# A change to a kernel

A Trainium2 kernel in Tile. Each change is traced through the code before it is run; then its result is given, and at the end why.

## The inputs

From the reference program:

~~~python
D_MODEL = 1024
BATCH = 1
SEQ = 512
DEPTH = 1
SB_HEADS = 16
SB_HEAD_DIM = 64
SB_WIDTH = SB_HEADS * SB_HEAD_DIM
RET_HEADS = 4
RET_QK_DIM = 256
RET_V_DIM = 2 * RET_QK_DIM
RET_QK_WIDTH = RET_HEADS * RET_QK_DIM
RET_V_WIDTH = RET_HEADS * RET_V_DIM
N_BRANCH = 2
BLOCK = 128
D_FF = -(-8 * D_MODEL // (3 * 256)) * 256
ROPE_BASE = 10000.0
EPS = 1e-6
N_MOD = 6
IN_SPLITS = (SB_WIDTH, 2 * SB_WIDTH, 3 * SB_WIDTH,
             3 * SB_WIDTH + RET_QK_WIDTH,
             3 * SB_WIDTH + 2 * RET_QK_WIDTH,
             3 * SB_WIDTH + 2 * RET_QK_WIDTH + RET_V_WIDTH,
             3 * SB_WIDTH + 2 * RET_QK_WIDTH + 2 * RET_V_WIDTH)
IN_WIDTH = 3 * SB_WIDTH + 2 * RET_QK_WIDTH + 2 * RET_V_WIDTH + N_BRANCH * D_MODEL
MEM_LEN = 256
MIX_WIDTH = D_MODEL
GDN_HEADS = 4
GDN_HEAD_DIM = 128
GDN_WIDTH = GDN_HEADS * GDN_HEAD_DIM
CFM_WIDTH = MIX_WIDTH - GDN_WIDTH
GDN_SHORT_CONV = 4
CHUNK = 64
CFM_KERNEL = 31
XATTN_HEADS = 4
D_FF_2 = 2816
FFN_CONV = 3
def setup_inputs(seed=0):
    out = dict(first_inputs(seed))
    for name, value in second_inputs(seed + 1).items():
        if name != "x":
            out[name + "_2"] = value
    return out
def setup_inputs(seed=0):
    import zlib
    import numpy as np
    out = dict(_drawn_inputs(seed))
    spreads = {}
    factors = {'g_norm1': 3.233,
     'b_branch': 8.0,
     'g_norm2': 3.221,
     'cfm_ln_b_2': 4.643,
     'ffn_conv_b_2': 3.966,
     'cfm_dw_b_2': 2.728}
    for name, (base, spread) in spreads.items():
        noise = np.random.default_rng([zlib.crc32(name.encode()), seed]).standard_normal(out[name].shape)
        drawn = base * np.exp(spread * noise) if base else spread * noise
        out[name] = jnp.asarray(drawn.astype(out[name].dtype))
    for name, factor in factors.items():
        out[name] = (out[name] * factor).astype(out[name].dtype)
    return out
~~~

## The kernel

This version passes the check below. Parts that the changes do not touch are left out, as marked.

~~~python
from contextlib import ExitStack
import numpy as np
import concourse.bass as bass
import concourse.tile as tile
from concourse import mybir
F32 = mybir.dt.float32
F32R = mybir.dt.float32r
AF = mybir.ActivationFunctionType
ALU = mybir.AluOpType
PSUM = bass.MemoryType.PSUM
T = 512
D = 1024
EPS = 1e-6
SB_SCALE = 64 ** -0.5
_PCOLS = [
    ("c", 8), ("b_ada", 48), ("g1", 8), ("bbr", 16), ("g2", 8), ("gf", 8), ("gmem", 8), ("ng", 48),
    ("gcw", 48), ("gng", 1), ("cw", 124), ("cb", 4), ("lng", 4), ("lnb", 4), ("fcw", 132), ("fcb", 44),
    ("dtb", 4), ("alog", 4),
]
_POFF = {}
_n = 0
for _name, _w in _PCOLS:
    _POFF[_name] = _n
    _n += _w
NPAR = _n
# ... lines 26 to 32 left out
def build(tc, I, out, stop=None, dbg=None):
    with ExitStack() as ctx:
        try:
            _build(ctx, tc, I, out, stop, dbg)
        except Stop:
            pass
def _build(ctx, tc, I, out, stop, dbg):
    nc = tc.nc
    V, A, G, PE, SY = nc.vector, nc.scalar, nc.gpsimd, nc.tensor, nc.sync
    class Phase:
        def __init__(self, name, bufs):
            self.cm = tc.tile_pool(name=name, bufs=bufs, reuse_waits="tile")
            self.pool, self.open = self.cm.__enter__(), True
            ctx.callback(self.close)
        def close(self):
            if self.open:
                self.open = False
                self.cm.__exit__(None, None, None)
    def dump(name, parts):
        if dbg is not None:
            dbg(name, parts)
    def stage(name):
        if stop == name:
            raise Stop()
    if True:
        con = ctx.enter_context(tc.tile_pool(name="con", bufs=1))
        wp = ctx.enter_context(tc.tile_pool(name="wp", bufs=3))
        ap_ = ctx.enter_context(tc.tile_pool(name="ap", bufs=1))
        xp = ctx.enter_context(tc.tile_pool(name="xp", bufs=1))
        dr = ctx.enter_context(tc.tile_pool(name="dr", bufs=1, space=bass.MemoryType.DRAM))
        sm = ctx.enter_context(tc.tile_pool(name="sm", bufs=2))
        pacc = ctx.enter_context(tc.tile_pool(name="pacc", bufs=4, space=PSUM))
        pw = ctx.enter_context(tc.tile_pool(name="pw", bufs=4, space=PSUM))
        def acc():
            return pacc.tile([128, 512], F32, tag="acc", name="acc")
        def ws():
            return pw.tile([128, 512], F32, tag="w", name="w")
        pv = con.tile([128, NPAR], F32, name="pv")
        SY.dma_start(pv, I["pv"])
        idn = con.tile([128, 128], F32, name="idn")
        SY.dma_start(idn, I["cst"][:, 0:128])
        ones = con.tile([128, 128], F32, name="ones")
        G.memset(ones, 1.0)
        mhalf = con.tile([128, 16], F32, name="mhalf")
        G.memset(mhalf, -0.5)
        def par(name, i=0, n=1):
            o = _POFF[name] + i
            return pv[:, o:o + n]
        def f32(t):
            return t.bitcast(F32)
        def atile(j, lo):
            n = f"a{'l' if lo else 'h'}{j}"
            return ap_.tile([128, 512], F32R, tag=n, name=n)
        def xtile(j):
            return xp.tile([128, 512], F32, tag=f"x{j}", name=f"x{j}")
        def split(hi, lo, src, scale=None):
            if scale is None:
                A.activation(hi, src, AF.Copy)
                V.tensor_tensor(lo, src, f32(hi), ALU.subtract)
            else:
                if isinstance(scale, float):
                    A.activation(hi, src, AF.Copy, scale=scale)
                else:
                    A.activation(hi, src, AF.Identity, scale=scale)
                V.scalar_tensor_tensor(lo, src, scale, f32(hi), ALU.mult, ALU.subtract)
        lo_eng = [V]
        def piece(W, c, k0, nk):
            raw = wp.tile([128, 1024], F32, tag="raw", name="raw")
            n = nk * 256
            SY.dma_start(raw[:, :n], W[c, :, k0 * 256:k0 * 256 + n])
            hi = wp.tile([128, 1024], F32R, tag="whi", name="whi")
            lo = wp.tile([128, 1024], F32R, tag="wlo", name="wlo")
            A.activation(hi[:, :n], raw[:, :n], AF.Copy)
            lo_eng[0].tensor_tensor(lo[:, :n], raw[:, :n], f32(hi[:, :n]), ALU.subtract)
            return hi, lo
        def kpieces(kt):
            return [(k0, min(4, kt - k0)) for k0 in range(0, kt, 4)]
        def dense(W, c, acts, evac, k_base=0):
            kt = len(acts)
            n = acts[0][0].shape[-1]
            ps = [acc(), acc()]
            for k0, nk in kpieces(kt):
                hi, lo = piece(W, c, k_base + k0, nk)
                for j in range(2):
                    for k in range(nk):
                        ah, al = acts[k0 + k]
                        wh = hi[:, k * 256 + j * 128:k * 256 + j * 128 + 128]
                        wl = lo[:, k * 256 + j * 128:k * 256 + j * 128 + 128]
                        first, last = k0 + k == 0, k0 + k == kt - 1
                        PE.matmul(ps[j][:, :n], wh, ah, start=first, stop=False)
                        PE.matmul(ps[j][:, :n], wh, al, start=False, stop=False)
                        PE.matmul(ps[j][:, :n], wl, ah, start=False, stop=last)
            for j in range(2):
                evac(j, ps[j][:, :n])
        def dense_tok(W, c, acts, evac):
            kt = len(acts)
            nb = acts[0][0].shape[-1] // 256
            ps = [acc() for _ in range(nb)]
            for k0, nk in kpieces(kt):
                hi, lo = piece(W, c, k0, nk)
                for tb in range(2 * nb):
                    o = ps[tb // 2][:, (tb % 2) * 256:(tb % 2) * 256 + 256]
                    for k in range(nk):
                        ah, al = acts[k0 + k]
                        ah, al = ah[:, tb * 128:tb * 128 + 128], al[:, tb * 128:tb * 128 + 128]
                        wh, wl = hi[:, k * 256:k * 256 + 256], lo[:, k * 256:k * 256 + 256]
                        first = k0 + k == 0 and tb % 2 == 0
                        last = k0 + k == kt - 1 and tb % 2 == 1
                        PE.matmul(o, ah, wh, start=first, stop=False)
                        PE.matmul(o, ah, wl, start=False, stop=False)
                        PE.matmul(o, al, wh, start=False, stop=last)
            for b in range(nb):
                evac(b, ps[b])
        def mm3(o, lh, ll, rh, rl, start, stop):
            PE.matmul(o, lh, rh, start=start, stop=False)
            PE.matmul(o, lh, rl, start=False, stop=False)
            PE.matmul(o, ll, rh, start=False, stop=stop)
        def tok_sums(sq, nb=4):
            ps = ws()
            for b in range(nb):
                PE.matmul(ps[:, b:b + 1], sq[:, b * 128:b * 128 + 128], ones[:, 0:1], start=True, stop=True)
            return ps
        def inv_sqrt(ps, n, scale, eps=EPS):
            v = sm.tile([128, 16], F32, tag="v", name="v")
            r = sm.tile([128, 16], F32, tag="r", name="r")
            V.tensor_scalar(v[:, :n], ps[:, :n], scale, eps, ALU.mult, ALU.add)
            G.tensor_tensor(r[:, :n], v[:, :n], mhalf[:, :n], ALU.pow)
            return r
        def bcast(col, nb=4):
            ps = ws()
            for b in range(nb):
                PE.matmul(ps[:, b * 128:b * 128 + 128], col[:, b:b + 1].to_broadcast([128, 128]), idn,
                          start=True, stop=True)
            return ps
        class SumSq:
            def __init__(self, pool, tag, n=512):
                self.pool, self.tag, self.n, self.acc = pool, tag, n, None
            def add(self, src, scale=1.0):
                if self.acc is None:
                    self.acc = self.pool.tile([128, self.n], F32, tag=self.tag + "a", name=self.tag + "a", bufs=1)
                    A.activation(self.acc, src, AF.Square, scale=scale)
                else:
                    s = self.pool.tile([128, self.n], F32, tag=self.tag, name=self.tag)
                    A.activation(s, src, AF.Square, scale=scale)
                    V.tensor_tensor(self.acc, self.acc, s, ALU.add)
        csil = con.tile([128, 8], F32, name="csil")
        A.activation(csil, par("c", 0, 8), AF.Tanh, scale=0.5)
        V.scalar_tensor_tensor(csil, csil, 1.0, par("c", 0, 8), ALU.add, ALU.mult)
        V.tensor_scalar(csil, csil, 0.5, None, ALU.mult)
        mod = con.tile([128, 48], F32, name="mod")
        def ada(q, pool):
            a = pool.tile([128, 1024], F32, tag="ada", name="ada", bufs=1)
            for k in range(8):
                w = wp.tile([128, 1024], F32, tag="raw", name="raw")
# ... lines 187 to 189 left out
                else:
                    V.scalar_tensor_tensor(a, w, csil[:, k:k + 1], a, ALU.mult, ALU.add)
            ps = ws()
            for j in range(8):
                PE.matmul(ps[:, j:j + 1], a[:, j * 128:j * 128 + 128], ones[:, 0:1], start=True, stop=True)
            V.tensor_tensor(mod[:, q * 8:q * 8 + 8], ps[:, 0:8], par("b_ada", q * 8, 8), ALU.add)
        sb = Phase("sb", 2)
        p = sb.pool
        xs = [xtile(j) for j in range(8)]
        for j in range(8):
            SY.dma_start(xs[j], I["xT"][j * 128:j * 128 + 128, :])
        neg = p.tile([128, 128], F32, name="neg", bufs=1)
        SY.dma_start(neg, I["cst"][:, 128:256])
        ss = SumSq(p, "rc")
        for j in range(8):
            ss.add(xs[j])
        R = bcast(inv_sqrt(tok_sums(ss.acc), 4, 1.0 / D))
        for j in range(8):
# ... lines 208 to 210 left out
        gs = con.tile([128, 8], F32, name="gs")
# ... lines 212 to 217 left out
        osb = [tuple(p.tile([128, 512], F32R, tag=f"o{s}{j}", name=f"o{s}{j}", bufs=1) for s in "hl")
               for j in range(8)]
        def sb_proj(g):
            def t3(nm):
                return p.tile([128, 512], F32R, tag=nm, name=nm, bufs=3)
            q, k, v = [], [], []
            def ev(dst, nm, scale):
                def f(j, ps):
                    t = (t3(nm + "h"), t3(nm + "l"))
                    split(t[0], t[1], ps, scale)
                    dst.append(t)
                return f
# ... lines 230 to 233 left out
        def sb_attn(g, q, k, v):
            for pr in range(2):
# ... lines 236 to 242 left out
                for u in units:
                    z = ws()
                    for hh, i, off in u:
                        r = slice(64 * hh, 64 * hh + 64)
                        w = (i + 1) * 128
                        mm3(z[:, off:off + w], qh[r, i * 128:i * 128 + 128], ql[r, i * 128:i * 128 + 128],
                            kh[r, 0:w], kl[r, 0:w], True, True)
                        V.tensor_tensor(z[:, off + w - 128:off + w], z[:, off + w - 128:off + w], neg, ALU.add)
                    l = p.tile([128, 512], F32, tag="l", name="l", bufs=3)
# ... lines 252 to 255 left out
                    rc = p.tile([128, 512], F32, tag="rc", name="rc", bufs=2)
                    a = p.tile([128, 512], F32, tag="a", name="a", bufs=5)
                    for hh, i, off in u:
# ... lines 259 to 261 left out
                        a_at[hh, i] = a[:, off:off + w]
                    V.tensor_tensor(rc, z, rc, ALU.subtract)
                    A.activation(a, rc, AF.Exp)
                at = {}
                for u in ([(0, 0, 0)], [(0, 1, 0), (0, 3, 384)], [(1, 0, 0)], [(1, 1, 0), (1, 3, 384)],
                          [(0, 2, 0), (1, 2, 256)]):
                    ps = ws()
                    for hh, j, off in u:
                        for i in range(j, 4):
                            PE.transpose(ps[:, off + (i - j) * 128:off + (i - j) * 128 + 128],
                                         a_at[hh, i][:, j * 128:j * 128 + 128], idn)
                    th = p.tile([128, 512], F32R, tag="ath", name="ath", bufs=5)
                    tl = p.tile([128, 512], F32R, tag="atl", name="atl", bufs=5)
# ... lines 275 to 277 left out
                for hh in range(2):
                    ps = ws()
                    for j in range(4):
                        vh, vl = (t[:, (j % 2) * 256 + pr * 128:(j % 2) * 256 + pr * 128 + 128] for t in v[j // 2])
# ... lines 282 to 295 left out
        for c in range(4):
            gts = []
            def ev_g(j, ps):
                t = p.tile([128, 512], F32, tag="l", name="l", bufs=3)
                A.activation(t, ps, AF.Sigmoid, bias=par("bbr", 2 * c + j))
                gts.append(t)
            def ev_m(j, ps):
                m = mg[2 * c + j] = xtile(2 * c + j)
                V.tensor_tensor(m, ps, gts[j], ALU.mult)
            dense(I["w_in"], 36 + c, h, ev_g)
# ... lines 306 to 311 left out
        cs = p.tile([128, 512], F32, name="cs", bufs=1)
        SY.dma_start(cs, I["rot"][0])
        sn = p.tile([128, 512], F32, name="sn", bufs=1)
        SY.dma_start(sn, I["rot"][1])
        ar = [p.tile([128, 512], F32, name=f"ar{j}", bufs=1) for j in range(8)]
        def rot_evac(dst, nm):
            got = {}
            def f(j, ps):
# ... lines 320 to 322 left out
                for s in range(2):
                    t1 = p.tile([128, 512], F32, tag="t1", name="t1")
                    t2 = p.tile([128, 512], F32, tag="t2", name="t2")
                    V.tensor_tensor(t1, got[0], sn if s else cs, ALU.mult)
                    V.tensor_tensor(t2, got[1], cs if s else sn, ALU.mult)
                    V.tensor_tensor(t1, t1, t2, ALU.add if s else ALU.subtract)
                    t = (p.tile([128, 512], F32R, tag=f"{nm}h{s}", name=f"{nm}h{s}", bufs=1),
                         p.tile([128, 512], F32R, tag=f"{nm}l{s}", name=f"{nm}l{s}", bufs=1))
# ... lines 331 to 333 left out
        for hd in range(4):
            dm = p.tile([128, 512], F32, tag="dm", name="dm")
            SY.dma_start(dm, I["dmask"][hd])
            q, k, v = [], [], {}
            dense(I["w_in"], 12 + hd, h, rot_evac(q, "q"))
            dense(I["w_in"], 16 + hd, h, rot_evac(k, "k"))
            for c in range(2):
                def ev_v(b, ps):
                    t = (p.tile([128, 512], F32R, tag=f"vh{c}{b}", name=f"vh{c}{b}", bufs=1),
                         p.tile([128, 512], F32R, tag=f"vl{c}{b}", name=f"vl{c}{b}", bufs=1))
                    split(t[0], t[1], ps)
                    v[c, b] = t
                dense_tok(I["w_in"], 20 + 2 * hd + c, h, ev_v)
            st = []
            for j in range(4):
                n = 512 - 128 * j
                ps = ws()
                for kk in range(2):
                    mm3(ps[:, :n], k[kk][0][:, j * 128:j * 128 + 128], k[kk][1][:, j * 128:j * 128 + 128],
                        q[kk][0][:, j * 128:512], q[kk][1][:, j * 128:512], kk == 0, kk == 1)
                s = p.tile([128, 512], F32, tag="t1", name="t1")
                V.tensor_tensor(s[:, :n], ps[:, :n], dm[:, :n], ALU.mult)
                t = (p.tile([128, n], F32R, tag=f"sh{j}", name=f"sh{j}", bufs=1),
                     p.tile([128, n], F32R, tag=f"sl{j}", name=f"sl{j}", bufs=1))
                split(t[0], t[1], s[:, :n])
                st.append(t)
            ss = SumSq(p, "t2")
            o = []
            for e in range(4):
                ps = ws()
                for j in range(4):
                    vh, vl = (t[:, (j % 2) * 256 + (e % 2) * 128:(j % 2) * 256 + (e % 2) * 128 + 128]
                              for t in v[e // 2, j // 2])
                    mm3(ps[:, j * 128:512], vh, vl, st[j][0], st[j][1], j == 0, j == 3)
                t = p.tile([128, 512], F32, tag=f"oo{e}", name=f"oo{e}", bufs=1)
                A.activation(t, ps, AF.Copy)
                ss.add(t)
                o.append(t)
            R = bcast(inv_sqrt(tok_sums(ss.acc), 4, 1.0 / 512))
# ... lines 373 to 375 left out
            def ev_gate(j, ps):
                e = len(og)
                sg = p.tile([128, 512], F32, tag="t1", name="t1")
                A.activation(sg, ps, AF.Silu)
                V.tensor_tensor(sg, sg, o[e], ALU.mult)
                t = (p.tile([128, 512], F32R, tag=f"gh{e}", name=f"gh{e}", bufs=1),
                     p.tile([128, 512], F32R, tag=f"gl{e}", name=f"gl{e}", bufs=1))
                split(t[0], t[1], sg)
                og.append(t)
            for c in range(2):
                dense(I["w_in"], 28 + 2 * hd + c, h, ev_gate)
            if hd == 0:
                dump("og0", [f32(t[0]) for t in og])
            for c in range(4):
                def ev_r(j, ps):
                    a = ar[2 * c + j]
                    if hd == 0:
                        A.activation(a, ps, AF.Copy)
                    else:
                        V.tensor_tensor(a, ps, a, ALU.add)
                dense(I["w_proj_ret"], c, og, ev_r, k_base=4 * hd)
        dump("ar", ar)
        stage("ret")
        for c in range(4):
            def ev_b(j, ps):
                m = mg[2 * c + j]
                t = p.tile([128, 512], F32, tag="t1", name="t1")
                A.activation(t, ps, AF.Sigmoid, bias=par("bbr", 8 + 2 * c + j))
                V.tensor_tensor(t, t, ar[2 * c + j], ALU.mult)
                V.tensor_tensor(m, m, t, ALU.add)
# ... lines 406 to 412 left out
        p = ff.pool
        xs = [xtile(j) for j in range(8)]
        for j in range(8):
            SY.dma_start(xs[j], I["xT"][j * 128:j * 128 + 128, :])
        ss = SumSq(p, "sq")
        for c in range(4):
            def ev_x(j, ps):
                x = xs[2 * c + j]
                V.scalar_tensor_tensor(x, ps, mod[:, 16 + 2 * c + j:17 + 2 * c + j], x, ALU.mult, ALU.add)
                ss.add(x)
            dense(I["w_out"], c, ms, ev_x)
        dump("x2", xs)
        stage("x2")
        gs2 = con.tile([128, 8], F32, name="gs2")
        V.scalar_tensor_tensor(gs2, mod[:, 32:40], 1.0, par("g2", 0, 8), ALU.add, ALU.mult)
        R = bcast(inv_sqrt(tok_sums(ss.acc), 4, 1.0 / D))
        h = [(atile(j, 0), atile(j, 1)) for j in range(8)]
        for j in range(8):
            t = p.tile([128, 512], F32, tag="t1", name="t1")
# ... lines 432 to 435 left out
        for c in range(11):
            sgs = []
            def ev_a(j, ps):
                sg = p.tile([128, 512], F32, tag="t1", name="t1")
                A.activation(sg, ps, AF.Silu)
                sgs.append(sg)
            def ev_u(j, ps):
                sg = sgs[j]
                V.tensor_tensor(sg, sg, ps, ALU.mult)
                i = 2 * c + j
                t = (p.tile([128, 512], F32R, tag=f"hh{i}", name=f"hh{i}", bufs=1),
                     p.tile([128, 512], F32R, tag=f"hl{i}", name=f"hl{i}", bufs=1))
                split(t[0], t[1], sg)
                hid.append(t)
            dense(I["w_ffn_in"], c, h, ev_a)
            dense(I["w_ffn_in"], 11 + c, h, ev_u)
        ss = SumSq(p, "sq")
        s2 = SumSq(p, "sr")
        gg = con.tile([128, 8], F32, name="gg")
        V.tensor_tensor(gg, par("gf", 0, 8), par("ng", 0, 8), ALU.mult)
        h = [(atile(j, 0), atile(j, 1)) for j in range(8)]
        for c in range(4):
            def ev_x(j, ps):
                i = 2 * c + j
                x = xs[i]
                V.scalar_tensor_tensor(x, ps, mod[:, 40 + i:41 + i], x, ALU.mult, ALU.add)
                split(h[i][0], h[i][1], x, gg[:, i:i + 1])
                ss.add(x)
                s2.add(x, scale=par("gf", i))
            dense(I["w_ffn_out"], c, hid, ev_x)
        dump("x3", xs)
        p1, p2 = tok_sums(ss.acc), tok_sums(s2.acc)
        r3 = con.tile([128, 4], F32, name="r3")
        r0 = con.tile([128, 4], F32, name="r0")
# ... lines 470 to 476 left out
        R0 = con.tile([128, 512], F32, name="R0")
        A.activation(R0, bcast(r0), AF.Copy)
        R = bcast(r3)
        for j in range(8):
            V.scalar_tensor_tensor(xs[j], xs[j], par("gf", j), R, ALU.mult, ALU.mult)
        dump("xf", xs)
        spill = dr.tile([D, T], F32, name="spill")
# ... lines 484 to 487 left out
        gd = Phase("gd", 2)
        p = gd.pool
        lo_eng[0] = G
        mk = p.tile([128, 9 * 128], F32, name="mk", bufs=1)
        SY.dma_start(mk, I["cst"][:, 256:256 + 9 * 128])
        utri, mcau = mk[:, 0:128], mk[:, 128:256]
        def lvl(i):
            m = mk[:, 256 + i * 128:384 + i * 128]
            return m.unsqueeze(1).to_broadcast([128, 4, 128])
        def c4(t):
            return t.rearrange("p (n c) -> p n c", n=4)
        w8 = p.tile([128, 64], F32, name="w8", bufs=1)
        SY.dma_start(w8, I["w_in_2ab"])
        w8h = p.tile([128, 64], F32R, name="w8h", bufs=1)
        w8l = p.tile([128, 64], F32R, name="w8l", bufs=1)
        split(w8h, w8l, w8)
        ps = acc()
        for k in range(8):
            mm3(ps[:8], w8h[:, k * 8:k * 8 + 8], w8l[:, k * 8:k * 8 + 8], h[k][0], h[k][1], k == 0, k == 7)
        ab = p.tile([8, 512], F32, name="ab", bufs=1)
        V.tensor_tensor(ab, ps[:8], R0[:8], ALU.mult)
        ps = ws()
        for n in range(4):
            PE.transpose(ps[:, n * 8:n * 8 + 8], ab[:, n * 128:n * 128 + 128], idn[:8, :8])
        def s16(nm):
            return p.tile([128, 16], F32, name=nm, bufs=1)
        abv = ps[:, :32].rearrange("p (n s h) -> p s h n", s=2, h=4)
        def hn(t):
            return t.rearrange("p (h n) -> p h n", h=4)
# ... lines 517 to 519 left out
        ea = p.tile([128, 4], F32, name="ea", bufs=1)
        A.activation(ea, par("alog", 0, 4), AF.Exp)
        A.activation(t1, av, AF.Abs)
        A.activation(t1, t1, AF.Exp, scale=-1.0)
        A.activation(t1, t1, AF.Ln, bias=1.0)
# ... lines 525 to 531 left out
        A.activation(t2, t2, AF.Exp, scale=-1.0)
        V.tensor_scalar(t2, t2, 1.0, None, ALU.add)
        V.reciprocal(t2, t2)
        V.tensor_tensor(beta, t1, t2, ALU.mult)
        ps = ws()
        PE.matmul(ps[:, 0:16], utri, gl_, start=True, stop=True)
        PE.matmul(ps[:, 16:32], ones, gl_, start=True, stop=True)
        gc, negc, kd, egl = s16("gc"), s16("negc"), s16("kd"), s16("egl")
        V.tensor_copy(gc, ps[:, 0:16])
        A.activation(egl, ps[:, 16:32], AF.Exp)
        V.tensor_tensor(kd, ps[:, 16:32], gc, ALU.subtract)
        A.activation(kd, kd, AF.Exp)
        A.activation(negc, gc, AF.Exp)
        V.tensor_scalar(negc, negc, -1.0, None, ALU.mult)
        def qkv_proj(grp, store):
            def ev(j, ps):
                i = 2 * grp + j
                hd, b = divmod(i, 3)
                ci = p.tile([128, 515], F32, tag="ci", name="ci")
                G.memset(ci[:, 0:3], 0.0)
                V.tensor_tensor(ci[:, 3:515], ps, R0, ALU.mult)
                y = p.tile([128, 512], F32, tag="cy", name="cy")
                cb = b * 4 + hd
                def tap(k):
                    return par("gcw", k * 12 + cb)
                A.activation(y, ci[:, 3:515], AF.Identity, scale=tap(3))
                for k in range(3):
                    V.scalar_tensor_tensor(y, ci[:, k:k + 512], tap(k), y, ALU.mult, ALU.add)
                t = p.tile([128, 512], F32, tag=f"s{'qkv'[b]}", name="s", bufs=4)
                A.activation(t, y, AF.Tanh, scale=0.5)
                V.scalar_tensor_tensor(t, t, 1.0, y, ALU.add, ALU.mult)
                store[hd, b] = t
            dense(I["w_in_2"], grp, h, ev)
        ogd = {}
        def gdn_head(hd, q, k, v):
            cols = slice(hd * 4, hd * 4 + 4)
            def col(t, n):
                return t[:, hd * 4 + n:hd * 4 + n + 1]
            def tmp(nm, bufs=2):
                return p.tile([128, 512], F32, tag=nm, name=nm, bufs=bufs)
            def tiny(nm):
                return p.tile([128, 8], F32, tag=nm, name=nm)
            ps = ws()
            for s, t in enumerate((q, k)):
                sq = tmp("gsq", 1)
                A.activation(sq, t, AF.Square)
                for n in range(4):
                    PE.matmul(ps[:, s * 4 + n:s * 4 + n + 1], sq[:, n * 128:n * 128 + 128], ones[:, 0:1],
                              start=True, stop=True)
            s2_, r2 = tiny("s2_"), tiny("r2")
            V.tensor_scalar(s2_, ps[:, 0:8], 4 * EPS, None, ALU.add)
            G.tensor_tensor(r2, s2_, mhalf[:, 0:8], ALU.pow)
            rho, rk = r2[:, 0:4], r2[:, 4:8]
            rv, br, br2, kdr = tiny("rv"), tiny("br"), tiny("br2"), tiny("kdr")
            V.scalar_tensor_tensor(rv[:, :4], s2_[:, 4:8], 0.5, rk, ALU.mult, ALU.mult)
            V.tensor_tensor(br[:, :4], beta[:, cols], rk, ALU.mult)
            V.tensor_tensor(br2[:, :4], br[:, :4], rk, ALU.mult)
            V.tensor_tensor(kdr[:, :4], kd[:, cols], rk, ALU.mult)
            gcb = bcast(gc[:, cols])
            dec, qe = tmp("dec"), tmp("qe")
            A.activation(qe, gcb, AF.Exp)
            for n in range(4):
                V.tensor_scalar(dec[:, n * 128:n * 128 + 128], gcb[:, n * 128:n * 128 + 128], col(gc, n), 0.0,
                                ALU.subtract, ALU.min)
            A.activation(dec, dec, AF.Exp)
            G.tensor_tensor(c4(dec), c4(dec), mcau.unsqueeze(1).to_broadcast([128, 4, 128]), ALU.mult)
            G.tensor_tensor(qe, qe, q, ALU.mult)
            kt, vt = ws(), ws()
            for n in range(4):
                sl = slice(n * 128, n * 128 + 128)
                PE.transpose(kt[:, sl], k[:, sl], idn)
                PE.transpose(vt[:, sl], v[:, sl], idn)
            ke, kdt, vr = tmp("ke", 1), tmp("kdt"), tmp("vr", 1)
            for n in range(4):
                sl = slice(n * 128, n * 128 + 128)
                A.activation(ke[:, sl], kt[:, sl], AF.Copy, scale=col(negc, n))
                A.activation(kdt[:, sl], kt[:, sl], AF.Copy, scale=kdr[:, n:n + 1])
                A.activation(vr[:, sl], vt[:, sl], AF.Copy, scale=rv[:, n:n + 1])
            g1, g2 = ws(), ws()
            for n in range(4):
                sl = slice(n * 128, n * 128 + 128)
                PE.matmul(g1[:, sl], k[:, sl], k[:, sl], start=True, stop=True)
                PE.matmul(g2[:, sl], k[:, sl], q[:, sl], start=True, stop=True)
            U, AT = tmp("U"), tmp("AT")
            for n in range(4):
                sl = slice(n * 128, n * 128 + 128)
                V.scalar_tensor_tensor(U[:, sl], g1[:, sl], br2[:, n:n + 1], dec[:, sl], ALU.mult, ALU.mult)
                V.scalar_tensor_tensor(AT[:, sl], g2[:, sl], rk[:, n:n + 1], dec[:, sl], ALU.mult, ALU.mult)
            ib = idn.unsqueeze(1).to_broadcast([128, 4, 128])
            Dm = tmp("Dm")
            G.tensor_tensor(c4(Dm), c4(U), lvl(0), ALU.mult)
            W, Tt = tmp("W"), tmp("Tt")
            V.tensor_tensor(c4(W), ib, c4(Dm), ALU.subtract)
            ps = ws()
            for n in range(4):
                sl = slice(n * 128, n * 128 + 128)
                PE.transpose(ps[:, sl], Dm[:, sl], idn)
            V.tensor_tensor(c4(Tt), ib, c4(ps), ALU.subtract)
            for lv in range(1, 7):
                Dm = tmp("Dm")
                G.tensor_tensor(c4(Dm), c4(U), lvl(lv), ALU.mult)
                ps = ws()
                for n in range(4):
                    sl = slice(n * 128, n * 128 + 128)
                    PE.matmul(ps[:, sl], Dm[:, sl], Tt[:, sl], start=True, stop=True)
                Y = tmp("Y")
                A.activation(Y, ps, AF.Copy)
                if lv < 6:
                    ps = ws()
                    for n in range(4):
                        sl = slice(n * 128, n * 128 + 128)
                        PE.matmul(ps[:, sl], W[:, sl], Y[:, sl], start=True, stop=True)
                    Tn = tmp("Tt")
                    V.tensor_tensor(Tn, Tt, ps, ALU.subtract)
                    Tt = Tn
                ps = ws()
                for n in range(4):
                    sl = slice(n * 128, n * 128 + 128)
                    PE.matmul(ps[:, sl], Y[:, sl], W[:, sl], start=True, stop=True)
                Wn = tmp("W")
                V.tensor_tensor(Wn, W, ps, ALU.subtract)
                W = Wn
            ps, ps2 = ws(), ws()
            for n in range(4):
                sl = slice(n * 128, n * 128 + 128)
                PE.matmul(ps[:, sl], W[:, sl], vr[:, sl], start=True, stop=True)
                PE.matmul(ps2[:, sl], ke[:, sl], W[:, sl], start=True, stop=True)
            u, tk = tmp("u"), tmp("tk")
            for n in range(4):
                sl = slice(n * 128, n * 128 + 128)
                A.activation(u[:, sl], ps[:, sl], AF.Copy, scale=br[:, n:n + 1])
            A.activation(tk, ps2, AF.Copy)
            op = acc()
            S = None
            for n in range(4):
                sl = slice(n * 128, n * 128 + 128)
                if n == 0:
                    vn = u[:, sl]
                else:
                    ps = ws()
                    PE.matmul(ps[:, 0:128], tk[:, sl], S, start=True, stop=True)
                    vn = p.tile([128, 128], F32, tag="vn", name="vn")
                    V.scalar_tensor_tensor(vn, ps[:, 0:128], br[:, n:n + 1], u[:, sl], ALU.mult, ALU.add)
                    PE.matmul(op[:, sl], S, qe[:, sl], start=True, stop=False)
                PE.matmul(op[:, sl], vn, AT[:, sl], start=n == 0, stop=True)
                if n < 3:
                    ps = ws()
                    PE.matmul(ps[:, 0:128], kdt[:, sl], vn, start=True, stop=True)
                    Sn = p.tile([128, 128], F32, tag="S", name="S")
                    if n == 0:
                        V.tensor_copy(Sn, ps[:, 0:128])
                    else:
                        V.scalar_tensor_tensor(Sn, S, col(egl, n), ps[:, 0:128], ALU.mult, ALU.add)
                    S = Sn
            o = xtile(hd)
            A.activation(o, op, AF.Copy)
            sq = tmp("gsq", 1)
            A.activation(sq, o, AF.Square)
            ps = tok_sums(sq)
            w, w2 = tiny("ow"), tiny("ow2")
            V.tensor_tensor(w2[:, :4], rho, rho, ALU.mult)
            V.tensor_tensor(w[:, :4], ps[:, :4], w2[:, :4], ALU.mult)
            V.tensor_scalar(w[:, :4], w[:, :4], 1.0 / (128 * 128), EPS, ALU.mult, ALU.add)
            G.tensor_tensor(w[:, :4], w[:, :4], mhalf[:, :4], ALU.pow)
            V.scalar_tensor_tensor(w[:, :4], w[:, :4], 128 ** -0.5, rho, ALU.mult, ALU.mult)
            V.scalar_tensor_tensor(o, o, par("gng"), bcast(w), ALU.mult, ALU.mult)
            ogd[hd] = o
        store = {}
        for grp in range(6):
            qkv_proj(grp, store)
            for hd in range(4):
                if hd not in ogd and all((hd, b) in store for b in range(3)):
                    gdn_head(hd, *(store[hd, b] for b in range(3)))
        dump("ogd", [ogd[i] for i in range(4)])
        ho = [None] * 8
        def put(j, src):
            ho[j] = (atile(j, 0), atile(j, 1))
            split(ho[j][0], ho[j][1], src, 0.5)
        cwh = p.tile([128, 124], F32, name="cwh", bufs=1)
        V.tensor_scalar(cwh, par("cw", 0, 124), 0.5, None, ALU.mult)
        cv = []
        for c in range(4):
            hold = {}
            def ev(j, ps):
                t = p.tile([128, 512], F32, tag="cy", name="cy")
                V.tensor_tensor(t, ps, R0, ALU.mult)
                hold[j] = t
                if j == 0:
                    return
                th = p.tile([128, 512], F32, tag="ct", name="ct")
                A.activation(th, t, AF.Tanh, scale=0.5)
                ci = p.tile([128, 542], F32, tag="li", name="li", bufs=3)
                G.memset(ci[:, 0:30], 0.0)
                V.scalar_tensor_tensor(ci[:, 30:542], th, 1.0, hold[0], ALU.add, ALU.mult)
                y = xtile(4 + c)
                A.activation(y, ci[:, 30:542], AF.Identity, scale=cwh[:, 30 * 4 + c:30 * 4 + c + 1], bias=par("cb", c))
                for k in range(30):
                    V.scalar_tensor_tensor(y, ci[:, k:k + 512], cwh[:, k * 4 + c:k * 4 + c + 1], y, ALU.mult, ALU.add)
                cv.append(y)
            dense(I["w_in_2"], 8 + c, h, ev)
        for c in range(2):
            def ev(j, ps):
                i = 2 * c + j
                g = p.tile([128, 512], F32, tag="cy", name="cy")
                V.tensor_tensor(g, ps, R0, ALU.mult)
                t = p.tile([128, 512], F32, tag="ct", name="ct")
                A.activation(t, g, AF.Tanh, scale=0.5)
                V.scalar_tensor_tensor(t, t, 1.0, g, ALU.add, ALU.mult)
                V.tensor_tensor(ogd[i], t, ogd[i], ALU.mult)
            dense(I["w_in_2"], 6 + c, h, ev)
        mh = []
        ss = SumSq(p, "msq", 256)
        def mem(j):
            t = p.tile([128, 256], F32, tag="mt", name="mt", bufs=2)
            SY.dma_start(t, I["memT"][j * 128:j * 128 + 128, :])
            return t
        for j in range(8):
            ss.add(mem(j))
        R = bcast(inv_sqrt(tok_sums(ss.acc, 2), 2, 1.0 / D), 2)
        for j in range(8):
            m = mem(j)
            V.scalar_tensor_tensor(m, m, par("gmem", j), R[:, :256], ALU.mult, ALU.mult)
            t = atile(j, 0)
            split(t[:, :256], t[:, 256:], m)
            mh.append((t[:, :256], t[:, 256:]))
        kvd = dr.tile([8, 128, 512], F32, name="kvd")
        for c in range(4):
            kvt = p.tile([128, 512], F32, tag="kvt", name="kvt")
            dense(I["xa_w_kv"], c, mh, lambda j, ps: A.activation(kvt[:, j * 256:j * 256 + 256], ps, AF.Copy))
            SY.dma_start(kvd[c], kvt)
        for c in range(4):
            kvt = p.tile([128, 512], F32, tag="kvt", name="kvt")
            dense_tok(I["xa_w_kv"], 4 + c, mh, lambda b, ps: A.activation(kvt, ps, AF.Copy))
            SY.dma_start(kvd[4 + c], kvt)
        dump("cv", cv)
        sa = p.tile([128, 512], F32, tag="cy", name="cy")
# ... lines 768 to 770 left out
        mu = p.tile([128, 4], F32, name="mu", bufs=1)
        V.tensor_scalar(mu, tok_sums(sa)[:, :4], 1.0 / 512, None, ALU.mult)
        M = bcast(mu)
        ss = SumSq(p, "ct")
        for j in range(4):
            V.tensor_tensor(cv[j], cv[j], M, ALU.subtract)
            ss.add(cv[j])
        R = bcast(inv_sqrt(tok_sums(ss.acc), 4, 1.0 / 512))
        lgh = p.tile([128, 8], F32, name="lgh", bufs=1)
        V.tensor_scalar(lgh, par("lng", 0, 8), 0.5, None, ALU.mult)
        for j in range(4):
            V.tensor_tensor(cv[j], cv[j], R, ALU.mult)
            th = p.tile([128, 512], F32, tag="cy", name="cy")
# ... lines 784 to 786 left out
        for j in range(4):
            put(j, ogd[j])
        for j in range(4):
            put(4 + j, cv[j])
        gd.close()
        km = Phase("km", 2)
        p = km.pool
        xs = [xtile(j) for j in range(8)]
        for j in range(8):
            SY.dma_start(xs[j], spill[j * 128:j * 128 + 128, :])
        ss = SumSq(p, "ct")
        ys = [None] * 8
        for c in range(4):
            def ev(j, ps):
                i = 2 * c + j
                ys[i] = p.tile([128, 512], F32, tag=f"ys{i}", name="ys", bufs=1)
                A.activation(ys[i], ps, AF.Copy)
                ss.add(ys[i])
            dense(I["w_out_2"], c, ho, ev)
        dump("y1", ys)
        def norm_add(ss, ys, gi, s_next, g_next):
            R = bcast(inv_sqrt(tok_sums(ss.acc), 4, 1.0 / D))
            hs = []
            for j in range(8):
                V.scalar_tensor_tensor(ys[j], ys[j], par("ng", gi * 8 + j), R, ALU.mult, ALU.mult)
                V.tensor_tensor(xs[j], xs[j], ys[j], ALU.add)
                t = (atile(j, 0), atile(j, 1))
                split(t[0], t[1], xs[j], par("ng", g_next * 8 + j))
                hs.append(t)
            for j in range(8):
                s_next.add(xs[j])
            return hs
        sn_ = SumSq(p, "ct")
        h = norm_add(ss, ys, 1, sn_, 2)
        r = inv_sqrt(tok_sums(sn_.acc), 4, 1.0 / D)
        V.tensor_scalar(r[:, :4], r[:, :4], 1.0 / 16, None, ALU.mult)
        A.activation(R0, bcast(r), AF.Copy)
        km.close()
        lo_eng[0] = V
# ... lines 826 to 830 left out
        for hd in range(4):
            q = []
            def ev(j, ps):
                t = p.tile([128, 512], F32, tag="t1", name="t1")
                V.tensor_tensor(t, ps, R0, ALU.mult)
                s = (p.tile([128, 512], F32R, tag=f"qh{j}", name="qh"), p.tile([128, 512], F32R, tag=f"ql{j}", name="ql"))
                split(s[0], s[1], t)
                q.append(s)
            dense(I["xa_w_q"], hd, h, ev)
            khl, vhl = ([p.tile([128, 512], F32R, tag=nm + s, name=nm + s) for s in "hl"] for nm in ("xk", "xv"))
            for hl, i in ((khl, hd), (vhl, 4 + hd)):
                raw = p.tile([128, 512], F32, tag="kvr", name="kvr")
                SY.dma_start(raw, kvd[i])
                split(hl[0], hl[1], raw)
            pt = [ws(), ws()]
            pe = []
            for b in range(2):
                ps = ws()
                for t in range(2):
                    tb = 2 * b + t
# ... lines 851 to 854 left out
                mx = sm.tile([128, 2], F32, tag="mx", name="mx")
                V.tensor_reduce(mx, ps.rearrange("p (t m) -> p t m", t=2), mybir.AxisListType.X, ALU.max)
                V.tensor_scalar(mx, mx, -1.0, None, ALU.mult)
                e = p.tile([128, 512], F32, tag="e", name="e")
                sums = sm.tile([128, 2], F32, tag="sums", name="sums")
# ... lines 860 to 868 left out
            for m in range(2):
# ... lines 870 to 872 left out
                s = (p.tile([128, 512], F32R, tag=f"ph{m}", name="ph", bufs=1), p.tile([128, 512], F32R, tag=f"pl{m}", name="pl", bufs=1))
                split(s[0], s[1], pt[m])
                ph.append(s)
            for d in range(2):
                ps = ws()
                for m in range(2):
                    vh, vl = (t[:, m * 256 + d * 128:m * 256 + d * 128 + 128] for t in vhl)
                    mm3(ps, vh, vl, ph[m][0], ph[m][1], m == 0, m == 1)
                i = len(ot)
                s = (p.tile([128, 512], F32R, name=f"oth{i}", bufs=1), p.tile([128, 512], F32R, name=f"otl{i}", bufs=1))
                split(s[0], s[1], ps)
                ot.append(s)
        ss = SumSq(p, "t1")
        for c in range(4):
            def ev(j, ps):
                i = 2 * c + j
                ys[i] = p.tile([128, 512], F32, tag=f"ys{i}", name="ys", bufs=1)
                A.activation(ys[i], ps, AF.Copy)
                ss.add(ys[i])
            dense(I["xa_w_o"], c, ot, ev)
        dump("y2", ys)
        sn_ = SumSq(p, "t1")
        h = norm_add(ss, ys, 3, sn_, 4)
        A.activation(R0, bcast(inv_sqrt(tok_sums(sn_.acc), 4, 1.0 / D)), AF.Copy)
        xa.close()
        dump("h2", xs)
# ... lines 899 to 902 left out
        for c in range(11):
            sgs = []
            def conv(ps, i, nm):
                ci = p.tile([128, 514], F32, tag="ci", name="ci")
                G.memset(ci[:, 0:2], 0.0)
                V.tensor_tensor(ci[:, 2:514], ps, R0, ALU.mult)
                y = p.tile([128, 512], F32, tag=nm, name=nm)
                A.activation(y, ci[:, 2:514], AF.Identity, scale=par("fcw", 88 + i), bias=par("fcb", i))
                for k in range(2):
                    V.scalar_tensor_tensor(y, ci[:, k:k + 512], par("fcw", k * 44 + i), y, ALU.mult, ALU.add)
                return y
            def ev_a(j, ps):
                y = conv(ps, 2 * c + j, "ya")
                A.activation(y, y, AF.Silu)
                sgs.append(y)
            def ev_u(j, ps):
                i = 2 * c + j
                y = conv(ps, 22 + i, "yb")
                V.tensor_tensor(y, y, sgs[j], ALU.mult)
                t = (p.tile([128, 512], F32R, name=f"hh{i}", bufs=1), p.tile([128, 512], F32R, name=f"hl{i}", bufs=1))
                split(t[0], t[1], y)
                hid.append(t)
            dense(I["ffn_w_up"], c, h, ev_a)
            dense(I["ffn_w_up"], 11 + c, h, ev_u)
        ss = SumSq(p, "ya")
        ys = [atile(j, 0).bitcast(F32) for j in range(8)]
        for c in range(4):
            def ev(j, ps):
                i = 2 * c + j
                A.activation(ys[i], ps, AF.Copy)
                ss.add(ys[i])
            dense(I["ffn_w_down"], c, hid, ev)
        R = bcast(inv_sqrt(tok_sums(ss.acc), 4, 1.0 / D))
# ... lines 936 to 956 left out
def _weights(w):
    k, n = w.shape
    return np.ascontiguousarray(
        w.reshape(k // 128, 128, n // 256, 256).transpose(2, 1, 0, 3).reshape(n // 256, 128, k // 128 * 256))
def _layout(inp):
    g = {k: np.asarray(v) for k, v in inp.items()}
    def cols(v):
        return v.reshape(-1, 128).T
    def rep(v):
        return np.broadcast_to(v.reshape(1, -1), (128, v.size))
# ... lines 967 to 982 left out
def kernel(**inputs):
    import concourse.bacc as bacc
    from concourse.bass_utils import run_bass_kernel_spmd
    arrays = _layout(inputs)
    nc = bacc.Bacc("TRN2", target_bir_lowering=False, num_devices=1)
    I = {k: nc.dram_tensor(k, v.shape, mybir.dt.from_np(v.dtype), kind="ExternalInput").ap()
         for k, v in arrays.items()}
    out = nc.dram_tensor("outT", (D, T), F32, kind="ExternalOutput").ap()
    with tile.TileContext(nc) as tc:
        build(tc, I, out)
    r = run_bass_kernel_spmd(nc, [arrays], core_ids=[0])
    return np.ascontiguousarray(r.results[0]["outT"].T).reshape(1, T, D)
~~~

## The check

Each version is built for the chip and then run in the instruction-level simulator with its race detector on. The run must end, and the outputs must be finite and agree with the reference within bounds. A version can fail by a data race, a semaphore race, a deadlock, NaN or inf, wrong values, a read of memory that it has not written, or a refusal by the build. The simulator fills memory that was never written with NaN and refuses most reads of bytes that still belong to an earlier tile. Tile gives a tile its slot at its first write; tiles of one tag take their slots in the order in which the code first writes them, while other ready work may be reordered; a deadlock over slots is found when the kernel is built.

## Change 1, to the kernel above

~~~diff
--- before.py
+++ after.py
@@ -587,6 +587,7 @@
             V.tensor_tensor(br[:, :4], beta[:, cols], rk, ALU.mult)
             V.tensor_tensor(br2[:, :4], br[:, :4], rk, ALU.mult)
             V.tensor_tensor(kdr[:, :4], kd[:, cols], rk, ALU.mult)
+            yield
             gcb = bcast(gc[:, cols])
             dec, qe = tmp("dec"), tmp("qe")
             A.activation(qe, gcb, AF.Exp)
@@ -596,6 +597,7 @@
             A.activation(dec, dec, AF.Exp)
             G.tensor_tensor(c4(dec), c4(dec), mcau.unsqueeze(1).to_broadcast([128, 4, 128]), ALU.mult)
             G.tensor_tensor(qe, qe, q, ALU.mult)
+            yield
             kt, vt = ws(), ws()
             for n in range(4):
                 sl = slice(n * 128, n * 128 + 128)
@@ -607,6 +609,7 @@
                 A.activation(ke[:, sl], kt[:, sl], AF.Copy, scale=col(negc, n))
                 A.activation(kdt[:, sl], kt[:, sl], AF.Copy, scale=kdr[:, n:n + 1])
                 A.activation(vr[:, sl], vt[:, sl], AF.Copy, scale=rv[:, n:n + 1])
+            yield
             g1, g2 = ws(), ws()
             for n in range(4):
                 sl = slice(n * 128, n * 128 + 128)
@@ -617,6 +620,7 @@
                 sl = slice(n * 128, n * 128 + 128)
                 V.scalar_tensor_tensor(U[:, sl], g1[:, sl], br2[:, n:n + 1], dec[:, sl], ALU.mult, ALU.mult)
                 V.scalar_tensor_tensor(AT[:, sl], g2[:, sl], rk[:, n:n + 1], dec[:, sl], ALU.mult, ALU.mult)
+            yield
             ib = idn.unsqueeze(1).to_broadcast([128, 4, 128])
             Dm = tmp("Dm")
             G.tensor_tensor(c4(Dm), c4(U), lvl(0), ALU.mult)
@@ -628,6 +632,7 @@
                 PE.transpose(ps[:, sl], Dm[:, sl], idn)
             V.tensor_tensor(c4(Tt), ib, c4(ps), ALU.subtract)
             for lv in range(1, 7):
+                yield
                 Dm = tmp("Dm")
                 G.tensor_tensor(c4(Dm), c4(U), lvl(lv), ALU.mult)
                 ps = ws()
@@ -636,6 +641,7 @@
                     PE.matmul(ps[:, sl], Dm[:, sl], Tt[:, sl], start=True, stop=True)
                 Y = tmp("Y")
                 A.activation(Y, ps, AF.Copy)
+                yield
                 if lv < 6:
                     ps = ws()
                     for n in range(4):
@@ -651,6 +657,7 @@
                 Wn = tmp("W")
                 V.tensor_tensor(Wn, W, ps, ALU.subtract)
                 W = Wn
+            yield
             ps, ps2 = ws(), ws()
             for n in range(4):
                 sl = slice(n * 128, n * 128 + 128)
@@ -661,10 +668,11 @@
                 sl = slice(n * 128, n * 128 + 128)
                 A.activation(u[:, sl], ps[:, sl], AF.Copy, scale=br[:, n:n + 1])
             A.activation(tk, ps2, AF.Copy)
-            op = acc()
+            o = xtile(hd)
             S = None
             for n in range(4):
                 sl = slice(n * 128, n * 128 + 128)
+                op = ws()[:, 0:128]
                 if n == 0:
                     vn = u[:, sl]
                 else:
@@ -672,8 +680,6 @@
                     PE.matmul(ps[:, 0:128], tk[:, sl], S, start=True, stop=True)
                     vn = p.tile([128, 128], F32, tag="vn", name="vn")
                     V.scalar_tensor_tensor(vn, ps[:, 0:128], br[:, n:n + 1], u[:, sl], ALU.mult, ALU.add)
-                    PE.matmul(op[:, sl], S, qe[:, sl], start=True, stop=False)
-                PE.matmul(op[:, sl], vn, AT[:, sl], start=n == 0, stop=True)
                 if n < 3:
                     ps = ws()
                     PE.matmul(ps[:, 0:128], kdt[:, sl], vn, start=True, stop=True)
@@ -682,9 +688,13 @@
                         V.tensor_copy(Sn, ps[:, 0:128])
                     else:
                         V.scalar_tensor_tensor(Sn, S, col(egl, n), ps[:, 0:128], ALU.mult, ALU.add)
+                if n:
+                    PE.matmul(op, S, qe[:, sl], start=True, stop=False)
+                PE.matmul(op, vn, AT[:, sl], start=n == 0, stop=True)
+                A.activation(o[:, sl], op, AF.Copy)
+                if n < 3:
                     S = Sn
-            o = xtile(hd)
-            A.activation(o, op, AF.Copy)
+                yield
             sq = tmp("gsq", 1)
             A.activation(sq, o, AF.Square)
             ps = tok_sums(sq)
@@ -697,11 +707,16 @@
             V.scalar_tensor_tensor(o, o, par("gng"), bcast(w), ALU.mult, ALU.mult)
             ogd[hd] = o
         store = {}
-        for grp in range(6):
-            qkv_proj(grp, store)
-            for hd in range(4):
-                if hd not in ogd and all((hd, b) in store for b in range(3)):
-                    gdn_head(hd, *(store[hd, b] for b in range(3)))
+        def together(*gens):
+            gens = list(gens)
+            while gens:
+                for g in list(gens):
+                    if next(g, 1):
+                        gens.remove(g)
+        for half in range(2):
+            for grp in range(3):
+                qkv_proj(3 * half + grp, store)
+            together(*(gdn_head(hd, *(store[hd, b] for b in range(3))) for hd in (2 * half, 2 * half + 1)))
         dump("ogd", [ogd[i] for i in range(4)])
         ho = [None] * 8
         def put(j, src):
~~~

### Trace

1. The hunks in order.
 - Hunks 1 to 4 put `yield` into `gdn_head` after `kdr`, `qe`, `vr` and `AT`. The function becomes a generator.
 - Hunks 5 and 6 put two `yield`s in each trip of `for lv in range(1, 7)`: at the top, and after `A.activation(Y, ps, AF.Copy)`.
 - Hunk 7 puts one after the level loop.
 - Hunk 8 replaces `op = acc()` by `o = xtile(hd)` and a per-trip `op = ws()[:, 0:128]`. This moves one bank of use from tag "acc" to tag "w".
 - Hunks 9 and 10 move the two `op` matmuls below `Sn`, copy `op` into `o[:, sl]` per trip, and yield per trip.
 - Hunk 11 drives heads in pairs through `together`, after three `qkv_proj` groups per half.
 - No pool tag, `bufs` value or shape of a `tmp` tile changes.

2. The driver. Do the generators run to the end? A yield hands back None, so `next(g, 1)` is falsy and the head stays. An exhausted head returns 1 and is removed, from `gens` while the loop walks the copy `list(gens)`. Each round therefore traces one segment of head 0, then one of head 1. The `ogd` entries are set before exhaustion, so `dump("ogd", ...)` finds all four. Host logic is sound.

3. The inputs. For half 0, groups 0 to 2 give i = 0..5, and `divmod(i, 3)` gives heads 0 and 1 with b = 0..2. Every `store[hd, b]` exists. Tags sq, sk and sv have `bufs=4`, and two heads hold two each. Half 1 gives i = 6..11, heads 2 and 3. This closes on `tag=f"s{'qkv'[b]}", name="s", bufs=4`.

4. The recurrence. Does moving the `op` matmuls change which state they read? At n = 0, S is None, `if n:` skips the first matmul, and `start=n == 0` makes the second one open its group. At n = 2, `Sn` is formed from S, then `PE.matmul(op, S, qe[:, sl], ...)` still names the old S, and only afterwards does `S = Sn` run. At n = 3 no `Sn` is made and S is the state from n = 2. `op` now has its own bank per trip, so its `start=True` clears no other open group's bits; the Trainium skill's PSUM page says such a clear covers a whole bank over the quadrants written. All four slices of `o` are written before `A.activation(sq, o, AF.Square)`. Values are right if the program can be ordered.

5. Slots, tag "Tt". `def tmp(nm, bufs=2)` gives two slots, shared by both heads since the tag does not carry `hd`. The segments of one head are: (1) norms, (2) decay, (3) transposes, (4) U and AT, (5) Dm, W, Tt, (6) level 1 Dm and Y, (7) level 1 Tn and Wn followed by level 2's yield. Round robin gives these first writes:
 - segment 5, head 0: Tt0 by `V.tensor_tensor(c4(Tt), ib, c4(ps), ALU.subtract)`, one slot;
 - segment 5, head 1: Tt0', the other slot;
 - segment 6 of each head writes no Tt;
 - segment 7, head 0: Tn by `V.tensor_tensor(Tn, Tt, ps, ALU.subtract)`, a third tile of the tag.
 Could one of the two slots be free by then? Head 0's Tt0 is an input of that very instruction, and its release depends on all accessors, this one included. Head 1's Tt0' is read by head 1's own level 1 subtract, whose output Tn' is the fourth tile of the tag and is first written after Tn. So Tn waits for Tt0 or Tt0'. Tt0 waits for Tn. Tt0' waits for Tn', which waits for Tn.

6. Could reordering escape this? Tiles of one tag are first written in code order, so head 0 cannot take its Tn before head 1's Tt0'. Other ready work moving earlier frees neither slot, since both are pinned by the subtracts themselves. Before the change, one head at a time held Tt0 and Tn, and level 2's tile took Tt0's slot after level 1's subtract. Two slots sufficed for one chain; two chains with one live tile each plus a new output need three. The cycle is closed on every schedule.

7. Tag "W" in the same segment: `V.tensor_tensor(Wn, W, ps, ALU.subtract)` reads head 0's W while head 1's W holds the other slot. It is an identical cycle. It would also exist at level 6, where `if lv < 6` drops Tn.

8. Tags with one slot. `ke, kdt, vr = tmp("ke", 1), tmp("kdt"), tmp("vr", 1)` in segment 3: head 1's ke waits for head 0's `PE.matmul(ps2[:, sl], ke[:, sl], W[:, sl], ...)`, which needs head 0's last W. That W lies behind head 1's first W by the tag order, and then behind step 7. Head 1's `kt` and `vt` stay unread meanwhile, holding two of the four "w" banks. By itself this might only delay head 1, but it depends on the blocked chain. `gsq` also has one slot, but its readers come in the same segment, so it merely serializes.

9. Tag "S", default two slots: at n = 0 both heads write an S; at n = 1 head 0's `V.scalar_tensor_tensor(Sn, S, ...)` reads its own and needs a third. It forms a later instance of the same cycle.

10. Remaining places. U, AT, dec, qe, kdt, u and tk have two slots for two heads, one tile each. Dm and Y are written and consumed within a level by work that waits on the chain only. `xtile(hd)` has one slot per index; the spill that ends the earlier `xs` tiles is in left-out lines (484 to 487), not guessed at. The meaning of `reuse_waits="tile"` in `Phase` is not shown either, but no wait policy can release a tile ahead of the instruction that reads it.

11. Weighing. The earliest certain fault is at level 1 of heads 0 and 1: the new Tt tile needs a slot whose two holders both wait on it. It holds on every schedule, and the W and S tags repeat it. The arithmetic and the PSUM groups raise nothing that would be met earlier. The forecast is a slot deadlock, expected to be found when the kernel is built.

Verdict before the run: it deadlocks (chance of passing: 3 in 100).

### Result

The version deadlocked.

~~~text
DeadlockException: Deadlock detected!
Tile mt_12069 (needed by I-12070, InstDMACopy from kernel.py::761) is waiting for a slot of tag 'mt' (without tag= or offset=, a tile's tag is its name) of pool 'gd' (bufs=2); all of that tag's slots are held by mt_12057, mt_12063.
Tile ke_10093 (needed by I-10096, InstActivation from kernel.py::609) is waiting for a slot of tag 'ke' (without tag= or offset=, a tile's tag is its name) of pool 'gd' (bufs=1); all of that tag's slots are held by ke_10068.
Tile vr_10095 (needed by I-10098, InstActivation from kernel.py::611) is waiting for a slot of tag 'vr' (without tag= or offset=, a tile's tag is its name) of pool 'gd' (bufs=1); all of that tag's slots are held by vr_10070.
Tile Dm_10262 (needed by I-10263, InstTensorTensor from kernel.py::637) is waiting for a slot of tag 'Dm' (without tag= or offset=, a tile's tag is its name) of pool 'gd' (bufs=2); all of that tag's slots are held by Dm_10216, Dm_10225.
Tile Tt_10193 (needed by I-10194, InstTensorTensor from kernel.py::651) is waiting for a slot of tag 'Tt' (without tag= or offset=, a tile's tag is its name) of pool 'gd' (bufs=2); all of that tag's slots are held by Tt_10151, Tt_10162.
Tile w_10202 (needed by I-10203, InstMatmult from kernel.py::649) is waiting for a slot of tag 'w' (without tag= or offset=, a tile's tag is its name) of pool 'pw' (bufs=4); all of that tag's slots are held by w_10083, w_10084, w_10188, w_10195.
Tile W_10200 (needed by I-10201, InstTensorTensor from kernel.py::658) is waiting for a slot of tag 'W' (without tag= or offset=, a tile's tag is its name) of pool 'gd' (bufs=2); all of that tag's slots are held by W_10150, W_10161.
Tile x4_12733 (needed by I-12741, InstDMACopy from kernel.py::811) is waiting for a slot of tag 'x4' (without tag= or offset=, a tile's tag is its name) of pool 'xp' (bufs=1); all of that tag's slots are held by x4_11519.
[cut]
~~~

## Trying a fix

Steps 5, 7 and 9 found it: Tt_10193 waits on Tt_10151 and Tt_10162, W_10200 on W_10150 and W_10161, and tag "S" would follow. Updating Tt and W in place needs no third slot; S, still read after Sn, needs three.

~~~diff
--- before.py
+++ after.py
@@ -648,14 +648,10 @@
                         sl = slice(n * 128, n * 128 + 128)
                         PE.matmul(ps[:, sl], W[:, sl], Y[:, sl], start=True, stop=True)
-                    Tn = tmp("Tt")
-                    V.tensor_tensor(Tn, Tt, ps, ALU.subtract)
-                    Tt = Tn
+                    V.tensor_tensor(Tt, Tt, ps, ALU.subtract)
                 ps = ws()
                 for n in range(4):
                     sl = slice(n * 128, n * 128 + 128)
                     PE.matmul(ps[:, sl], Y[:, sl], W[:, sl], start=True, stop=True)
-                Wn = tmp("W")
-                V.tensor_tensor(Wn, W, ps, ALU.subtract)
-                W = Wn
+                V.tensor_tensor(W, W, ps, ALU.subtract)
             yield
             ps, ps2 = ws(), ws()
@@ -684,5 +680,5 @@
                     ps = ws()
                     PE.matmul(ps[:, 0:128], kdt[:, sl], vn, start=True, stop=True)
-                    Sn = p.tile([128, 128], F32, tag="S", name="S")
+                    Sn = p.tile([128, 128], F32, tag="S", name="S", bufs=3)
                     if n == 0:
                         V.tensor_copy(Sn, ps[:, 0:128])
~~~

Each head keeps one Tt and one W, whose matmul readers precede the in-place write. Three S slots cover two live states plus one output. Head 1's ke and vr still wait for head 0's last level, pinning kt and vt, but the chains need only the other two banks. S costs 512 bytes per partition in a nearly full SBUF, with some allocations unseen. A pass is likely. Chance of passing: 85 in 100.

The patched version passed the check.

The run confirms that in-place Tt and W with three S slots let the paired heads be ordered; it was not run on a chip. The patch cures the fault and keeps the interleaving. No hunk ran alone; that S needs `bufs=3` rests on step 9 and the code, not on a run. The patch leaves `tmp("ke", 1)` and `tmp("vr", 1)` as they were, so head 1's `ke` and `vr` still wait for head 0's.

## Why change 1 failed

The rule comes from the check's text and the message: tiles of one tag are first written in code order, and a tile waits until a slot of its tag is free. The tag does not carry the head.

The same lines stood in the passing kernel, where `gdn_head` finished one head before the next, so one live tile and one output fitted two slots.

On a chip. The build stops while the instructions are being ordered, so no program exists and nothing reaches a chip.

The trace in hindsight. The forecast of a slot deadlock was right, and step 5 decided it; the message bears out step 7 as well.

On step 8: `kt` is also read into `kdt`, which has two slots. The blocked `ke` read is enough to hold its bank. Step 8's caution that this wait by itself might only delay head 1 is borne out: the patched version passes with `ke` and `vr` still at one slot.

Step 9's S cycle does not appear in the printed part of the message. The code supports it, and the patched version avoids it through `bufs=3`, but no run tried two S slots with Tt and W mended.

The doubt in step 10 over `reuse_waits="tile"` is settled in so far as it did not prevent the deadlock. The spill behind `xtile(hd)` rests on left-out lines; the patched version keeps `o = xtile(hd)` and passes, so it is no fault there.

To carry over. When two instances of a routine are interleaved over shared pool tags, count for each rotating tag the live tiles of all instances that cannot be released before the new output is written, add that output, and compare the sum with `bufs`. A holder that can be released without the new output, such as head 0's `ke`, only makes it wait. A tag whose new tile reads its predecessor needs one slot more than the number of interleaved chains unless it is updated in place.
